# A change to a kernel

A Trainium2 kernel in raw Bass. Each change is traced through the code before it is run; then its result is given, and at the end why.

## The inputs

From the reference program:

~~~python
D_MODEL = 2048
BATCH = 1
SEQ = 256
DEPTH = 2
N_MIXERS = 2
N_GLA_LAYERS = (DEPTH + 1) // 2
N_FOX_LAYERS = DEPTH // 2
GLA_HEADS = 4
GLA_KEY_DIM = D_MODEL // 2
GLA_VAL_DIM = D_MODEL
GLA_HEAD_K = GLA_KEY_DIM // GLA_HEADS
GLA_HEAD_V = GLA_VAL_DIM // GLA_HEADS
GLA_GATE_RANK = 16
GLA_GATE_TEMP = 16.0
GLA_CHUNK = 64
GLA_IN = 2 * GLA_KEY_DIM + 2 * GLA_VAL_DIM + GLA_GATE_RANK
FOX_HEAD_DIM = 128
FOX_HEADS = D_MODEL // FOX_HEAD_DIM
FOX_BLOCK = 128
FOX_IN = 4 * D_MODEL + FOX_HEADS
D_FF = ((8 * D_MODEL + 2) // 3 + 255) // 256 * 256
RMS_EPS = 1e-6
kernel_name = "hybrid_gla_fox_interleaved"
_drawn_inputs = setup_inputs
def setup_inputs(seed: int = 0) -> dict:
    key = jax.random.key(seed)
    ks = jax.random.split(key, 17)
    f32 = jnp.float32
    def nrm(k, shape, scale):
        return jax.random.normal(k, shape, f32) * scale
    D = D_MODEL
    return {
        "x": nrm(ks[0], (BATCH, SEQ, D), 1.0),
        "norm_mix": 1.0 + nrm(ks[1], (DEPTH, D), 0.02),
        "norm_ffn": 1.0 + nrm(ks[2], (DEPTH, D), 0.02),
        "gla_w_in": nrm(ks[3], (N_GLA_LAYERS, D, GLA_IN), D ** -0.5),
        "gla_w_g2": nrm(ks[4], (N_GLA_LAYERS, GLA_GATE_RANK, GLA_KEY_DIM), GLA_GATE_RANK ** -0.5),
        "gla_b_g2": nrm(ks[5], (N_GLA_LAYERS, GLA_KEY_DIM), 0.02),
        "gla_o_gain": 1.0 + nrm(ks[6], (N_GLA_LAYERS, GLA_HEAD_V), 0.02),
        "gla_w_o": nrm(ks[7], (N_GLA_LAYERS, GLA_VAL_DIM, D), GLA_VAL_DIM ** -0.5),
        "fox_w_in": nrm(ks[8], (N_FOX_LAYERS, D, FOX_IN), D ** -0.5),
        "fox_b_f": 1.0 + nrm(ks[9], (N_FOX_LAYERS, FOX_HEADS), 0.1),
        "fox_q_gain": 1.0 + nrm(ks[10], (N_FOX_LAYERS, FOX_HEAD_DIM), 0.02),
        "fox_k_gain": 1.0 + nrm(ks[11], (N_FOX_LAYERS, FOX_HEAD_DIM), 0.02),
        "fox_w_o": nrm(ks[12], (N_FOX_LAYERS, D, D), D ** -0.5),
        "ffn_w_gate": nrm(ks[13], (DEPTH, D, D_FF), D ** -0.5),
        "ffn_w_up": nrm(ks[14], (DEPTH, D, D_FF), D ** -0.5),
        "ffn_w_down": nrm(ks[15], (DEPTH, D_FF, D), D_FF ** -0.5),
    }
def setup_inputs(seed=0):
    import zlib
    import numpy as np
    out = dict(_drawn_inputs(seed))
    spreads = {}
    factors = {'norm_ffn': 3.019,
     'gla_b_g2': 8.0,
     'gla_o_gain': 4.389,
     'fox_b_f': 36.2,
     'fox_q_gain': 32.992,
     'fox_k_gain': 34.592}
    for name, (base, spread) in spreads.items():
        noise = np.random.default_rng([zlib.crc32(name.encode()), seed]).standard_normal(out[name].shape)
        drawn = base * np.exp(spread * noise) if base else spread * noise
        out[name] = __import__('jax').numpy.asarray(drawn.astype(out[name].dtype))
    for name, factor in factors.items():
        out[name] = (out[name] * factor).astype(out[name].dtype)
    return out
~~~

## The kernel

This version passes the check below. Parts that the changes do not touch are left out, as marked.

~~~python
from contextlib import ExitStack
import numpy as np
import concourse.bass as bass
from concourse import mybir
F32 = mybir.dt.float32
F32R = mybir.dt.float32r
U32 = mybir.dt.uint32
ALU = mybir.AluOpType
ACT = mybir.ActivationFunctionType
AX = mybir.AxisListType
P = 128
Q = 32
SLOTS = 4
KC_CHUNK = 2
N = 512
TB = 2
# ... lines 17 to 19 left out
class Lin:
    def __init__(self, base, per=0, reg=None):
        self.base, self.per, self.reg = base, per, reg
    def __add__(self, k):
        return Lin(self.base + k, self.per, self.reg)
    def __mul__(self, k):
        return Lin(self.base * k, self.per * k, self.reg)
    def rounds(self):
        assert self.per % SLOTS == 0
        return Lin(self.base // SLOTS, self.per // SLOTS, self.reg)
    @property
    def v(self):
        return self.base if self.reg is None else self.reg * self.per + self.base
def wait(eng, sem, count):
    if count.reg is not None or count.base > 0:
        eng.wait_ge(sem, count.v)
def build(nc, x, norm_mix, norm_ffn, gla_w_in, gla_w_g2, gla_b_g2, gla_o_gain, gla_w_o,
          fox_w_in, fox_b_f, fox_q_gain, fox_k_gain, fox_w_o, w_gate, w_up, w_down, out):
    S, D = x.shape[1], x.shape[2]
# ... lines 39 to 42 left out
    FT = DFF // N
    HC = DFF // P
    HCH = HC // KC_CHUNK
# ... lines 46 to 49 left out
    GH = D // HV
# ... lines 51 to 55 left out
    C = {}
# ... lines 57 to 69 left out
    SEVEN = 4
    ORDER = [("one", 0, j) for j in range(SEVEN, SEVEN + 6)]
# ... lines 72 to 79 left out
    GU0, GU1 = 3, FT - 1
    GU = GU1 - GU0
    ORDER_GU = [("one", 0, j) for j in range(1, 7)] + [("seven", 0, 0), ("seven", 1, 0), ("one", 0, 7)]         + [("one", 1, j) for j in range(1, CH)]
    def down_step(layer, pp, j):
        return layer * (GU + DT // 2 * SEVEN) + GU + pp * SEVEN + j
    def gate_step(layer, i):
        base = layer * (GU + DT // 2 * SEVEN) - GU0
        return Lin(base + i) if isinstance(i, int) else Lin(base, 1, i)
    def gate_count(layer, i, per=1):
        base = layer * GU - GU0
        return Lin((base + i) * per) if isinstance(i, int) else Lin(base * per, per, i)
    def gate_chunk(c_up, i):
        return Lin(c_up + 2 * CH * i) if isinstance(i, int) else Lin(c_up, 2 * CH, i)
# ... lines 93 to 97 left out
    with ctx:
# ... lines 99 to 111 left out
        raw = sb("raw", [P, SLOTS, KC_CHUNK * N])
# ... lines 113 to 144 left out
        K = 1024
# ... lines 146 to 172 left out
        ac = at("gla_ac", [P, GH, P], 86 * K)
# ... lines 174 to 188 left out
        s_raw = [over(f"sum_raw{i}", [P, 2, 4, P], a) for i, a in enumerate(s_at)]
        s_lo = [over(f"sum_lo{i}", [P, 2, 4, P], a, F32R) for i, a in enumerate(s_at)]
        xt_half = 4 * KC * S // 2
        g_hi = at("gate_diff_hi", [P, 4, N], 36 * K, F32R)
        g_lo = at("gate_diff_lo", [P, 4, N], 80 * K, F32R)
        g_raw, g_sum = at("gate_diff_raw", [P, 4, N], 80 * K), at("gate_product_sums", [P, 4, N], 80 * K)
        xs_hi, xs_lo = (at(f"x_sum_{i}", [P, 4, P], (34 + 44 * (i == "lo")) * K, F32R) for i in ("hi", "lo"))
        xs_raw = at("x_sum_raw", [P, 4, P], 78 * K)
        d_hi = over("diff_hi", [P, 4, N], xt_at + xt_half, F32R)
        d_lo = over("diff_lo", [P, 4, N], xt_at + 3 * xt_half, F32R)
        d_raw = over("diff_raw", [P, 4, N], xt_at + 3 * xt_half)
        u_sum = over("product_sums", [P, 4, N], xt_at + 3 * xt_half)
        c_dram = nc.dram_tensor("minus_c", [FH, S], F32, kind="Internal").ap()
        acc = ctx.enter_context(nc.psum_tensor("acc", [P, 2, TB, N], F32))
        tp = ctx.enter_context(nc.psum_tensor("tp", [P, 4, S], F32))
        wk = ctx.enter_context(nc.psum_tensor("wk", [P, 2, N], F32))
        wk4 = wk[:, :, :].rearrange("p b (f t) -> p (b f) t", t=S)
        landed = [sem(f"chunk_landed_{s}") for s in range(SLOTS)]
        hi_done, lo_done, chunk_used = sem("hi_done"), sem("lo_done"), sem("chunk_used")
# ... lines 208 to 244 left out
        diff_raw, diff_hi, diff_lo, diff_used = (sem("differences_made"), sem("differences_high"),
                                                 sem("differences_low"), sem("seven_products"))
        x_sum_raw, x_sum_hi, x_sum_lo = sem("x_sums_made"), sem("x_sums_high"), sem("x_sums_low")
        diff_part = sem("first_differences_made")
        p1_gate, gate_sums, gate_joined, up_joined = (sem("first_gate_product_read"), sem("gate_sums_made"),
                                                      sem("gate_joined"), sem("up_joined"))
        p1_read, u_made, x_joined = sem("first_product_read"), sem("product_sums_made"), sem("x_joined")
        seven_acc = [tp[:, 2 * i:2 * i + 2, :].rearrange("p a t -> p (a t)") for i in range(2)]             + [wk[:, i, :] for i in range(2)]
        block = ctx.enter_context(nc.Block())
        GAIN_MIX0, GAIN_MIX1, GAIN_FFN0, GAIN_FFN1, GAIN_O, BIAS_G, GAIN_QK = 0, 16, 32, 48, 64, 68, 76
        ROW_LOADS = 5
        @block.sync
        def _(sp):
            def load(src, row, col, c, j):
                slot = j % SLOTS
                wait(sp, lo_done, c + (j - SLOTS + 1))
                sp.dma_start(
                    raw[:, slot, :].rearrange("p (k n) -> p k n", n=N),
                    src[row:row + KC_CHUNK * P, bass.ds(col, N) if not isinstance(col, int) else slice(col, col + N)]
                    .rearrange("(k p) n -> p k n", p=P)).then_inc(landed[slot], 16)
            def project(src, col0, tiles, c0):
                with sp.Fori(0, tiles // 2) as i:
                    for j in range(2 * CH):
                        load(src, j % CH * KC_CHUNK * P, i * (2 * N) + (col0 + j // CH * N),
                             Lin(c0, 2 * CH, i), j)
            def swiglu(layer, c_up, c_down):
                plain = [("one", j // CH, j % CH) for j in range(2 * CH)]
                for i in range(FT):
                    for n, (kind, t, j) in enumerate(ORDER_GU if GU0 <= i < GU1 else plain):
                        load((w_gate, w_up)[t][layer], j * KC_CHUNK * P, i * N, gate_chunk(c_up, i), n)
                for i in range(DT // 2):
                    for n, (kind, t, j) in enumerate(ORDER):
                        load(w_down[layer], j * KC_CHUNK * P, i * (2 * N) + t * N, Lin(c_down + 2 * HCH * i), n)
            def load_x(h):
                s = slice(h * KC_CHUNK * P, (h + 1) * KC_CHUNK * P)
                sp.dma_start(xres[:, :, s], x[0, :, s].rearrange("(b p) n -> p b n", p=P)) \
                    .then_inc(x_landed[h], 16)
            x_before = {0: (0,), 1: (1,), 2: (2,), 3: (3,), 4: (4, 5), 5: (6,), 6: (7,)}
            for j in range(2 * CH):
                for h in x_before.get(j, ()):
                    load_x(h)
                load(gla_w_in[0], j % CH * KC_CHUNK * P, j // CH * N, Lin(C["gla_in"]), j)
# ... lines 287 to 293 left out
            for b in range(TB):
                sp.wait_ge(staged, G["ffn1"] + FT + DT + b)
                sp.dma_start(out[0, b * P:(b + 1) * P, (DT - 1) * N:DT * N], stage[:, b, :]).then_inc(last_stored, 16)
            sp.wait_ge(last_stored, 16 * TB)
        @block.tensor
        def _(pe):
# ... lines 300 to 308 left out
            def tile(pair, c, off, hi, lo, chunks=CH, turn_n=None, mid=None, before=None, ready=None,
                     rows_first=False, second=ident):
                for j in range(chunks):
# ... lines 312 to 324 left out
                    slot = (c.base + off + j) % SLOTS
                    wait(pe, lo_done, c + (off + j + 1))
                    order = [(r, b) for r in range(KC_CHUNK) for b in range(TB)]
                    if rows_first and j == chunks - 1:
                        order = [(r, b) for b in range(TB) for r in range(KC_CHUNK)]
                    for r, b in order:
                        k = j * KC_CHUNK + r
                        wh = w_hi[:, slot, r * N:(r + 1) * N]
                        wl = w_lo[:, slot, r * N:(r + 1) * N]
                        o = acc[:, pair, b, :]
                        xh, xl = hi[:, k, b * P:(b + 1) * P], lo[:, k, b * P:(b + 1) * P]
                        pe.matmul(o, xh, wh, start=(k == 0), stop=False)
                        pe.matmul(o, xh, wl, start=False, stop=False)
                        last = pe.matmul(o, xl, wh, start=False, stop=(k == chunks * KC_CHUNK - 1))
                        if rows_first and j == chunks - 1 and (r, b) == (KC_CHUNK - 1, 0):
# ... lines 340 to 345 left out
            def seven_products(c, n, j, step, first, last, ends, layer):
                a, b = (c + n) % SLOTS, (c + n + 1) % SLOTS
                i, jj = j // 2, j % 2
                k = KC_CHUNK * j
                block0, block1 = slice(0, P), slice(P, S)
                upper, lower = slice(0, N), slice(N, 2 * N)
                pe.wait_ge(lo_done, c + n + 2)
                if first:
                    pe.wait_ge(sum_lo, SEVEN // 2 * (layer + 1))
                three(seven_acc[0], ht_hi[:, k, block0], ht_lo[:, k, block0], w_hi[:, a, upper], w_lo[:, a, upper],
                      first, last)
                three(acc[:, 0, 0, :], ht_hi[:, k + 1, block0], ht_lo[:, k + 1, block0], w_hi[:, a, lower],
# ... lines 358 to 368 stand in the diff
                      d_lo[:, 3, :], False, ends).then_inc(diff_used, 1)
            def gate_up(layer, c_up, i):
                c = gate_chunk(c_up, i)
                step = gate_step(layer, i)
                block0, block1 = slice(0, P), slice(P, S)
                upper, lower = slice(0, N), slice(N, 2 * N)
                for n, (kind, t, j) in enumerate(ORDER_GU):
                    a = (c.base + n) % SLOTS
                    if kind == "seven" and t == 0:
                        b = a + 1
                        wait(pe, lo_done, c + (n + 2))
                        if isinstance(i, int):
                            pe.wait_ge(x_sum_lo, layer + 1)
                        three(seven_acc[0], xt_hi[:, 0, block0], xt_lo[:, 0, block0], w_hi[:, a, upper],
                              w_lo[:, a, upper], True, True)
                        three(acc[:, 0, 0, :], xt_hi[:, 1, block0], xt_lo[:, 1, block0], w_hi[:, a, lower],
# ... lines 385 to 393 stand in the diff
                    elif kind == "one":
                        wait(pe, lo_done, c + (n + 1))
                        for r in range(KC_CHUNK):
                            for b in range(TB):
                                k = KC_CHUNK * j + r
                                rows, cols = slice(b * P, (b + 1) * P), slice(r * N, (r + 1) * N)
                                begins = r == 0 and (n == 0 or (t == 1 and b == 1 and j == 1))
                                last = three(acc[:, t, b, :], xt_hi[:, k, rows], xt_lo[:, k, rows], w_hi[:, a, cols],
                                             w_lo[:, a, cols], begins, j == CH - 1 and r == KC_CHUNK - 1)
                        last.then_inc(chunk_used, 1)
            def down(c, layer, ready):
                for pp in range(DT // 2):
                    c0 = c + pp * 2 * HCH
                    for n, (kind, t, j) in enumerate(ORDER):
                        if kind == "seven":
                            if t == 0:
                                seven_products(c0, n, j, down_step(layer, pp, j), j == 0,
                                               j == SEVEN - 1, n + 1 == LAST0, layer)
                            continue
                        if pp == 0 and t == 0 and j == HCH - 2:
                            pe.wait_ge(tp_hi, ready)
                            pe.wait_ge(tp_lo, ready)
                        slot = (c0 + n) % SLOTS
                        pe.wait_ge(lo_done, c0 + n + 1)
                        ends = (t == 1 and j == HCH - 1) or n == LAST0
                        final = n == 2 * HCH - 1 and layer == 1 and pp == DT // 2 - 1
                        order = [(r, b) for r in range(KC_CHUNK) for b in range(TB)]
                        if final:
                            order = [(r, b) for b in range(TB) for r in range(KC_CHUNK)]
                        for r, b in order:
                            k = KC_CHUNK * j + r
                            rows, cols = slice(b * P, (b + 1) * P), slice(r * N, (r + 1) * N)
                            begins = r == 0 and (n == 0 or (t == 1 and b == 1 and j == SEVEN))
                            last = three(acc[:, t, b, :], ht_hi[:, k, rows], ht_lo[:, k, rows], w_hi[:, slot, cols],
                                         w_lo[:, slot, cols], begins, ends and r == KC_CHUNK - 1)
                            if final and (r, b) == (KC_CHUNK - 1, 0):
# ... lines 430 to 446 left out
            def out_and_ffn(c_o, g_o, c_up, g_up, c_down, g_down, second):
# ... lines 448 to 450 left out
                tile(0, Lin(c_up), 0, xt_hi, xt_lo, turn_n=Lin(g_up - 1))
                tile(1, Lin(c_up), CH, xt_hi, xt_lo)
                with pe.Fori(1, GU0) as i:
                    cc = Lin(c_up, 2 * CH, i)
# ... lines 455 to 457 left out
                gate_up(layer, c_up, GU0)
                with pe.Fori(GU0 + 1, GU1) as i:
                    gate_up(layer, c_up, i)
                for i in range(GU1, FT):
                    tile(0, Lin(c_up + 2 * CH * i), 0, xt_hi, xt_lo)
                    tile(1, Lin(c_up + 2 * CH * i), CH, xt_hi, xt_lo)
                pe.wait_ge(tp_hi, g_up + FT - 1)
                pe.wait_ge(tp_lo, g_up + FT - 1)
                down(c_down, int(g_down is None), g_up + FT)
            def half_turn(h):
# ... lines 468 to 473 left out
                for kk in range(KC_CHUNK):
                    for b in range(TB):
                        k = KC_CHUNK * h + kk
# ... lines 477 to 504 left out
            def z_product(half):
                pe.wait_ge(nr_split, 3)
                pe.wait_ge(g2_lo, 1)
                if half == 1:
                    pe.wait_ge(z_abs, 1)
                    pe.wait_ge(z_min, 1)
                for f in range(4):
                    last = pe.matmul(wk4[:, f, :], w_g2s[:, (4 * half + f) * P:(4 * half + f + 1) * P],
                                     nrS[:, :], start=True, stop=True)
                last.then_inc(z_mm, 1)
            def level_product(m):
                kind = levels[m]
# ... lines 517 to 524 left out
                for b in range(TB if kind == "diag" else 1):
# ... lines 526 to 626 left out
        def _(ac):
            chain = [0]
            def link(ins):
                ins.then_inc(act_chain, 1)
                chain[0] += 1
                ac.wait_ge(act_chain, chain[0])
            def hi(c, j):
                slot = (c.base + j) % SLOTS
                cj = c + j
                wait(ac, landed[slot], cj.rounds() * 16 + 16)
                wait(ac, chunk_used, cj + (1 - SLOTS))
                nc.scalar.activation(w_hi[:, slot, :], raw[:, slot, :], ACT.Copy).then_inc(hi_done, 1)
# ... lines 639 to 656 left out
            def long_tail(c, off):
                with ac.Fori(0, 3) as i:
                    for j in range(SLOTS):
                        hi(Lin(c.base + off + 8, SLOTS, i), j)
                for j in range(20, HCH):
                    hi(c, off + j)
            def sums_hi(i):
                ac.wait_ge(sum_raw, i + 1)
                nc.scalar.activation(s_hi[i % (SEVEN // 2)][:, :, :, :], s_raw[i % (SEVEN // 2)][:, :, :, :],
                                     ACT.Copy).then_inc(sum_hi, 1)
            def read_p1(g):
# ... lines 668 to 675 stand in the diff
                    for n, (kind, t, j) in enumerate(ORDER):
                        if (kind, t) == ("seven", 1):
                            slot = (c0 + n) % SLOTS
                            ac.wait_ge(landed[slot], (c0 + n) // SLOTS * 16 + 16)
                            ac.wait_ge(chunk_used, c0 + n + 1 - SLOTS)
                            nc.scalar.activation(w_hi[:, slot, N:2 * N], raw[:, slot, N:2 * N],
                                                 ACT.Copy).then_inc(hi_done, 1)
                            diff_high(down_step(layer, pp, j))
                        else:
                            hi(Lin(c0), n)
                        if (pp, n) in events:
                            events[pp, n]()
            def gate_up(layer, c_up, i, silu, turn):
                c = gate_chunk(c_up, i)
                for n, (kind, t, j) in enumerate(ORDER_GU):
                    if (kind, t) == ("seven", 1):
                        slot = (c.base + n) % SLOTS
                        wait(ac, landed[slot], (c + n).rounds() * 16 + 16)
# ... lines 694 to 701 stand in the diff
                        wait(ac, diff_used, gate_step(layer, i) + 1)
                        nc.scalar.activation(g_sum[:, 0, :], seven_acc[0], ACT.Copy).then_inc(p1_gate, 1)
                    if n == 14:
                        silu()
                        turn()
            def x_sums_hi(layer):
                ac.wait_ge(x_sum_raw, layer + 1)
                nc.scalar.activation(xs_hi[:, :, :], xs_raw[:, :, :], ACT.Copy).then_inc(x_sum_hi, 1)
            def squares(n, norm, t):
                src = stage[:, :, :] if n is not None else xres[:, :, t * N:(t + 1) * N]
                if n is not None:
                    ac.wait_ge(staged, n + 1)
                elif t:
                    ac.wait_ge(squared, t)
                for b in range(TB):
                    last = nc.scalar.activation(act[:, b, :], src[:, b, :], ACT.Square,
                                                accum_out=sumsq[:, norm, b, t:t + 1])
                last.then_inc(squared, 1)
            def turn_x(n, gain, t, src=tp):
                ac.wait_ge(turned, n + 1)
                for kk in range(4):
                    k = 4 * t + kk
                    last = nc.scalar.activation(xt_hi[:, k, :], src[:, kk, :], ACT.Copy,
                                                scale=gcol[:, gain + k:gain + k + 1])
                last.then_inc(tp_hi, 1)
            def turn_h(n, t):
                wait(ac, turned, n + 1)
                nc.scalar.activation(ht_hi[:, bass.ds(t.v * 4, 4), :] if t.reg is not None
                                     else ht_hi[:, 4 * t.base:4 * t.base + 4, :],
                                     hraw[:, :, :], ACT.Copy).then_inc(tp_hi, 1)
            def turn_y(n, t, gain):
                ac.wait_ge(turned, n + 1)
                if gain is None:
                    nc.scalar.activation(yt_hi[:, 4 * t:4 * t + 4, :], tp[:, :, :], ACT.Copy).then_inc(tp_hi, 1)
                    return
                for kk in range(4):
                    last = nc.scalar.activation(yt_hi[:, 4 * t + kk, :], tp[:, kk, :], ACT.Copy,
                                                scale=gcol[:, gain + kk:gain + kk + 1])
                last.then_inc(tp_hi, 1)
            def scaled(dst, pair, used, scale, func, done, free=None):
# ... lines 742 to 744 left out
                for b in range(TB):
                    last = nc.scalar.activation(dst(b), acc[:, pair, b, :], func,
                                                scale=scale[:, b:b + 1])
                last.then_inc(done, 1)
            def narrow_split(src, hl, which):
                ac.wait_ge(narrow_landed[which], 16)
                nc.scalar.activation(hl[:, :], src[:, :], ACT.Copy).then_inc(narrow_hi, 1)
            def narrow_read(which):
                ac.wait_ge(narrow_mm, which + 1)
                nc.scalar.activation(narrow[:, :], wk[0:R, 0, 0:S], ACT.Copy)
                nc.scalar.activation(narrow_low[:, :], wk[Q:Q + R, 0, 0:S], ACT.Copy).then_inc(narrow_out, 1)
            def out_and_ffn(c_o, g_o, c_up, g_up, c_down, g_down, norm, first, first_turn, after):
# ... lines 757 to 761 left out
                def silu(i):
                    count = i if isinstance(i, int) else 0
                    reg = i is not None and not isinstance(i, int)
                    wait(ac, chunk_used, Lin(c_up + CH, 2 * CH, i) if reg else Lin(c_up + (2 * count + 1) * CH))
# ... lines 766 to 772 left out
                tile(Lin(c_up), 0, lambda: squares(g_o + 3, norm, 3), lambda: turn_x(g_o + 3, gain, 3))
                layer = int(g_down is None)
                tile(Lin(c_up), CH, lambda: silu(None), lambda: x_sums_hi(layer))
                for i in range(1, 1 + SEVEN // 2):
                    cc = Lin(c_up + i * 2 * CH)
# ... lines 778 to 780 left out
                assert GU0 == 1 + SEVEN // 2
                def silu_joined(i):
                    wait(ac, gate_joined, gate_count(layer, i) + 1)
# ... lines 784 to 787 left out
                gate_up(layer, c_up, GU0, lambda: silu_joined(GU0), lambda: turn_h(Lin(g_up - 1 + GU0), Lin(GU0 - 1)))
                with ac.Fori(GU0 + 1, GU1) as i:
                    gate_up(layer, c_up, i, lambda: silu_joined(i), lambda: turn_h(Lin(g_up - 1, 1, i), Lin(-1, 1, i)))
                for i in range(GU1, FT):
                    cc = Lin(c_up + i * 2 * CH)
# ... lines 793 to 802 left out
                down(c_down, layer, events)
            def load_narrow(dst, src, which):
                ac.wait_ge(pad_made, 1 + which)
                ac.dma_start(dst[:, 0:KC * NW].rearrange("p (k r) -> p k r", r=NW)[:, :, 0:R],
                             src.rearrange("(k p) r -> p k r", p=P)).then_inc(narrow_landed[which], 16)
# ... lines 808 to 813 left out
            def load_rows(r0, src):
                ac.dma_start(grow[r0:r0 + src.shape[0], :], src) \
# ... lines 816 to 818 left out
            link(nc.scalar.activation(act[:, 0, 0:2], nhalf[:, 0:2], ACT.Copy))
            def small_loads(j):
# ... lines 821 to 823 left out
                elif j == 1:
# ... lines 825 to 827 left out
                elif j == 2:
                    load_narrow(wn, gla_w_in[0][:, 2 * KD + 2 * D:2 * KD + 2 * D + R], 0)
                elif j == 3:
# ... lines 831 to 842 left out
            c0 = Lin(C["gla_in"])
            def gla_rstd():
# ... lines 845 to 847 left out
                nc.scalar.activation(grstd[:, 1:2], wk[:, 1, 1:2], ACT.Copy).then_inc(grstd_ready, 1)
# ... lines 849 to 860 left out
            def gate_weights():
                ac.wait_ge(small_landed, 64)
                nc.scalar.activation(w_g2s[:, :], w_g2[:, :], ACT.Copy).then_inc(g2_hi, 1)
            def z_read(half):
                ac.wait_ge(z_mm, half + 1)
# ... lines 866 to 952 left out
            def scale_k(t):
# ... lines 954 to 958 left out
                nc.scalar.activation(s, s, ACT.Copy, scale=gqk[:, 0:1]).then_inc(k_scaled, 1)
# ... lines 960 to 989 left out
            def prob_read(h0):
                for h in (h0, h0 + 1):
                    ac.wait_ge(prob_turned, h + 1)
                    src = tp[:, 2 * (h % 2):2 * (h % 2) + 2, :].rearrange("p a t -> p (a t)")
                    nc.scalar.activation(pT[:, h, :], src[:, 0:3 * P], ACT.Copy).then_inc(pT_done, 1)
# ... lines 995 to 1003 left out
            def empty1(t):
                if t < DT:
                    scaled(lambda b: fv[:, b, t * N:(t + 1) * N], t % 2, Lin(C_FV + (t + 1) * CH), rstd[:, 2, :],
                           ACT.Copy, fv_done)
# ... lines 1008 to 1019 left out
        def _(ve):
            chain = [0]
            def link(ins):
                ins.then_inc(dve_chain, 1)
                chain[0] += 1
                ve.wait_ge(dve_chain, chain[0])
            def lo(c, j):
                slot = (c.base + j) % SLOTS
                wait(ve, hi_done, c + (j + 1))
                nc.vector.tensor_tensor(w_lo[:, slot, :], raw[:, slot, :], w_hi[:, slot, :].bitcast(F32),
                                        ALU.subtract).then_inc(lo_done, 1)
            def tile(c, off, empty=None, turned_tile=None, mid=None, chunks=CH, late=None, swaps=None, after_8=None,
                     swapped_tile=None):
                for j in range(8):
                    lo(c, off + j)
# ... lines 1035 to 1046 left out
                if chunks > CH:
                    if after_8 is not None:
                        after_8()
                    with ve.Fori(0, 3) as i:
                        for j in range(SLOTS):
                            lo(Lin(c.base + off + 8, SLOTS, i), j)
                    for j in range(20, HCH):
                        lo(c, off + j)
            def add_x(n, m, pair, used, t, saved):
# ... lines 1056 to 1061 left out
                nc.vector.tensor_tensor(stage[:, :, :], acc[:, pair, :, :], xres[:, :, t * N:(t + 1) * N],
                                        ALU.add).then_inc(staged, 1)
            def turn_x(n, gain, t, src=tp):
                ve.wait_ge(tp_hi, n + 1)
                for kk in range(4):
                    k = 4 * t + kk
                    last = nc.vector.scalar_tensor_tensor(
                        out=xt_lo[:, k, :], in0=src[:, kk, :], scalar=gcol[:, gain + k:gain + k + 1],
                        in1=xt_hi[:, k, :].bitcast(F32), op0=ALU.mult, op1=ALU.subtract)
                last.then_inc(tp_lo, 1)
            QUADS = [(i, j) for i in range(4) for j in range(4)]
            def swap_h(n, first, count):
# ... lines 1074 to 1077 left out
                src = stage[:, :, :].rearrange("p b (k c) -> p b k c", c=P)
                dst = hraw[:, :, :].rearrange("p k (b t) -> p b k t", t=P)
                for i, j in QUADS[first:first + count]:
                    last = nc.vector.transpose(dst[32 * j:32 * j + 32, :, :, 32 * i:32 * i + 32],
                                               src[32 * i:32 * i + 32, :, :, 32 * j:32 * j + 32])
                if first + count == len(QUADS):
                    last.then_inc(turned, 1)
            def turn_h(n, t):
                wait(ve, turned, n + 1)
                wait(ve, tp_hi, n + 1)
                s = bass.ds(t.v * 4, 4) if t.reg is not None else slice(4 * t.base, 4 * t.base + 4)
                nc.vector.tensor_tensor(ht_lo[:, s, :], hraw[:, :, :], ht_hi[:, s, :].bitcast(F32),
                                        ALU.subtract).then_inc(tp_lo, 1)
            def sums(i):
                src = hraw[:, :, :].rearrange("p (j r) (b t) -> p j r b t", r=KC_CHUNK, t=P)
                a11, a12, a21, a22 = (src[:, :, r, b, :] for b in range(TB) for r in range(KC_CHUNK))
# ... lines 1094 to 1096 left out
                nc.vector.tensor_tensor(dst[:, :, 2, :], a11, a21, ALU.subtract)
                link(nc.vector.tensor_tensor(dst[:, :, 0, :], a21, a22, ALU.add))
                link(nc.vector.tensor_tensor(dst[:, :, 1, :], dst[:, :, 0, :], a11, ALU.subtract))
                nc.vector.tensor_tensor(dst[:, :, 3, :], a12, dst[:, :, 1, :], ALU.subtract).then_inc(sum_raw, 1)
            def sums_lo(i):
# ... lines 1102 to 1104 left out
                nc.vector.tensor_tensor(s_lo[ii][:, :, :, :], s_raw[ii][:, :, :, :], s_hi[ii][:, :, :, :].bitcast(F32),
                                        ALU.subtract).then_inc(sum_lo, 1)
            def x_sums(layer):
                x4 = hraw[:, 0:KC_CHUNK, :]
                link(nc.vector.tensor_tensor(x4, xt_hi[:, 0:KC_CHUNK, :].bitcast(F32),
                                             xt_lo[:, 0:KC_CHUNK, :].bitcast(F32), ALU.add))
                a11, a12, a21, a22 = (hraw[:, r, b * P:(b + 1) * P] for b in range(TB) for r in range(KC_CHUNK))
                nc.vector.tensor_tensor(xs_raw[:, 2, :], a11, a21, ALU.subtract)
                link(nc.vector.tensor_tensor(xs_raw[:, 0, :], a21, a22, ALU.add))
                link(nc.vector.tensor_tensor(xs_raw[:, 1, :], xs_raw[:, 0, :], a11, ALU.subtract))
                nc.vector.tensor_tensor(xs_raw[:, 3, :], a12, xs_raw[:, 1, :], ALU.subtract).then_inc(x_sum_raw, 1)
            def x_sums_low(layer):
                ve.wait_ge(x_sum_raw, layer + 1)
                ve.wait_ge(x_sum_hi, layer + 1)
                nc.vector.tensor_tensor(xs_lo[:, :, :], xs_raw[:, :, :], xs_hi[:, :, :].bitcast(F32),
                                        ALU.subtract).then_inc(x_sum_lo, 1)
            def gate_up(layer, c_up, i, hidden, turn, swap):
                c = gate_chunk(c_up, i)
                step = gate_step(layer, i)
# ... lines 1124 to 1152 stand in the diff
                        swap(2 * (n - 3) if n < 6 else 2 * (n - 5))
                    if n == 12:
                        wait(ve, p1_gate, gate_count(layer, i) + 1)
                        nc.vector.tensor_tensor(g_sum[:, 2, :], seven_acc[2], g_sum[:, 0, :],
                                                ALU.add).then_inc(gate_sums, 1)
                    if n == 13:
# ... lines 1159 to 1164 left out
                                                ALU.add).then_inc(gate_sums, 1)
                        wait(ve, chunk_used, c + 9)
                        nc.vector.tensor_tensor(act[:, :, :], acc[:, 0, :, :], g_sum[:, 0:2, :],
                                                ALU.add).then_inc(gate_joined, 1)
                    if n == 14:
                        turn()
# ... lines 1171 to 1183 stand in the diff
                p1, p5, p6, p7 = seven_acc
                x = [[xres[:, b, (t + i) * N:(t + i + 1) * N] for b in range(TB)] for i in range(2)]
                u = [u_sum[:, i, :] for i in range(4)]
                if part == 0:
                    ve.wait_ge(p1_read, g + 1)
                    nc.vector.tensor_tensor(x[0][0], x[0][0], u[0], ALU.add).then_inc(x_joined, 1)
                    nc.vector.tensor_tensor(u[0], p6, u[0], ALU.add).then_inc(u_made, 1)
                elif part == 1:
# ... lines 1192 to 1194 left out
                elif part == 2:
# ... lines 1196 to 1200 left out
                    nc.vector.tensor_tensor(x[1][0], x[1][0], u[2], ALU.add).then_inc(x_joined, 1)
                    nc.vector.tensor_tensor(x[1][1], x[1][1], u[3], ALU.add).then_inc(x_joined, 1)
                    ve.wait_ge(x_joined, 4 * g + 4)
            def down(c, layer, events):
                for pp in range(DT // 2):
                    c0 = c + pp * 2 * HCH
# ... lines 1207 to 1222 stand in the diff
                            events[pp, n]()
            def turn_y(n, t, gain):
                ve.wait_ge(tp_hi, n + 1)
                if gain is None:
                    nc.vector.tensor_tensor(yt_lo[:, 4 * t:4 * t + 4, :], tp[:, :, :],
                                            yt_hi[:, 4 * t:4 * t + 4, :].bitcast(F32),
                                            ALU.subtract).then_inc(tp_lo, 1)
                    return
                for kk in range(4):
                    k = 4 * t + kk
                    last = nc.vector.scalar_tensor_tensor(
                        out=yt_lo[:, k, :], in0=tp[:, kk, :], scalar=gcol[:, gain + kk:gain + kk + 1],
                        in1=yt_hi[:, k, :].bitcast(F32), op0=ALU.mult, op1=ALU.subtract)
                last.then_inc(tp_lo, 1)
            def narrow_split(src, hl, which):
                ve.wait_ge(narrow_hi, which + 1)
                w, v = (t[:, 0:KC * NW].rearrange("p (k r) -> p k r", r=NW) for t in (src, hl))
                nc.vector.tensor_tensor(v[:, :, Q:Q + R], w[:, :, 0:R], v[:, :, 0:R].bitcast(F32),
                                        ALU.subtract).then_inc(narrow_lo, 1)
# ... lines 1242 to 1246 left out
            def out_and_ffn(c_o, g_o, c_up, g_up, c_down, g_down, m, norm, first, first_turn, saved):
# ... lines 1248 to 1256 left out
                def hidden(i):
                    wait(ve, chunk_used, Lin(c_up + (i.base + 1) * 2 * CH, i.per * 2 * CH, i.reg))
# ... lines 1259 to 1269 left out
                tile(Lin(c_up), 0, lambda: add_o(3), lambda: turn_x(g_o + 3, gain, 3))
                tile(Lin(c_up), CH, mid=lambda: x_sums(norm // 2))
# ... lines 1272 to 1275 left out
                tile(Lin(c_up), 2 * CH, lambda: hidden(Lin(0)), swaps=gate_swaps(Lin(g_up)))
# ... lines 1277 to 1280 left out
                tile(Lin(c_up), 3 * CH, None, lambda: turn_sums(Lin(g_up), 0), swaps=up_swaps(Lin(g_up)))
                x_sums_low(layer)
                for i in range(2, 1 + SEVEN // 2):
                    sums_lo(layer * (SEVEN // 2) + i - 2)
                    n = Lin(g_up - 1 + i)
                    tile(Lin(c_up + i * 2 * CH), 0, lambda: hidden(Lin(i - 1)), swaps=gate_swaps(n))
                    tile(Lin(c_up + i * 2 * CH), CH, None, lambda: turn_sums(n, i - 1), swaps=up_swaps(n))
                sums_lo(layer * (SEVEN // 2) + SEVEN // 2 - 1)
                def hidden_joined(i):
                    end = gate_chunk(c_up, i)
                    wait(ve, chunk_used, end)
                    wait(ve, gate_sums, gate_count(layer, i, 3))
# ... lines 1293 to 1296 left out
                    wait(ve, up_joined, gate_count(layer, i))
# ... lines 1298 to 1302 left out
                gate_up(layer, c_up, GU0, lambda: hidden(Lin(GU0 - 1)), lambda: turn_h(Lin(g_up - 1 + GU0), Lin(GU0 - 1)),
                        lambda first: swap_h(Lin(g_up - 1 + GU0), first, 2))
                with ve.Fori(GU0 + 1, GU1) as i:
                    gate_up(layer, c_up, i, lambda: hidden_joined(i), lambda: turn_h(Lin(g_up - 1, 1, i), Lin(-1, 1, i)),
                            lambda first: swap_h(Lin(g_up - 1, 1, i), first, 2))
                for i in range(GU1, FT):
                    cc = Lin(c_up + 2 * CH * i)
                    n = Lin(g_up - 1 + i)
                    tile(cc, 0, lambda: hidden_joined(i) if i == GU1 else hidden(Lin(i - 1)), swaps=gate_swaps(n))
                    tile(cc, CH, None, lambda: turn_h(n, Lin(i - 1)), swaps=up_swaps(n))
                events = {}
                def swapped(n, pp, at):
                    for i, where in enumerate(at):
# ... lines 1316 to 1322 left out
                for t, pp, n in ((0, 0, DONE + 4), (1, 1, 2), (2, 1, DONE + 4)):
                    used = c_down + (t + 1) * HCH if t % 2 else c_down + (t // 2) * 2 * HCH + LAST0 + 1
# ... lines 1325 to 1331 left out
                down(c_down, layer, events)
# ... lines 1333 to 1335 left out
            c0 = Lin(C["gla_in"])
            def half_x(h):
                ve.wait_ge(half_hi, h + 1)
                for kk in range(KC_CHUNK):
                    k = KC_CHUNK * h + kk
                    last = nc.vector.scalar_tensor_tensor(
                        out=xt_lo[:, k, :], in0=tp[:, 2 * (h % 2) + kk, :],
                        scalar=gcol[:, GAIN_MIX0 + k:GAIN_MIX0 + k + 1], in1=xt_hi[:, k, :].bitcast(F32),
                        op0=ALU.mult, op1=ALU.subtract)
                last.then_inc(half_lo, 1)
            def swap_qk(t, first, count):
# ... lines 1347 to 1349 left out
                src = stage[:, :, :].rearrange("p b (k c) -> p b k c", c=P)
                dst = (qT if t < QT else kT)[:, f:f + 4, :].rearrange("p k (b t) -> p b k t", t=P)
                for i, j in QUADS[first:first + count]:
                    last = nc.vector.transpose(dst[32 * j:32 * j + 32, :, :, 32 * i:32 * i + 32],
                                               src[32 * i:32 * i + 32, :, :, 32 * j:32 * j + 32])
# ... lines 1355 to 1367 left out
            def narrow_T_read():
# ... lines 1369 to 1376 left out
                nc.vector.tensor_tensor(nrS[2 * Q:2 * Q + R, :], nrT[:, :], nrS[0:R, :].bitcast(F32),
                                        ALU.subtract).then_inc(nr_split, 1)
                ve.wait_ge(g2_hi, 1)
                s = slice(Q, Q + R)
                nc.vector.tensor_tensor(w_g2s[s, :], w_g2[s, :], w_g2s[s, :].bitcast(F32), ALU.subtract).then_inc(g2_lo, 1)
            def z_read(half):
                ve.wait_ge(z_mm, half + 1)
                ve.wait_ge(z_abs, half + 1)
# ... lines 1385 to 1389 left out
            def gate_u():
# ... lines 1391 to 1393 left out
                nc.vector.scalar_tensor_tensor(out=bT[:, :, :], in0=uu[:, :, :], scalar=1.0, in1=absz[:, :, :],
                                               op0=ALU.subtract, op1=ALU.subtract).then_inc(u_done, 1)
# ... lines 1396 to 1399 left out
            def running_sums():
# ... lines 1401 to 1411 left out
                nc.vector.tensor_tensor(dec[:, :, P:S], gtot[:, :, 1:2].to_broadcast([P, GF, P]), bT[:, :, P:S],
                                        ALU.subtract).then_inc(b_done, 1)
# ... lines 1414 to 1433 left out
            def keep(m):
# ... lines 1435 to 1438 left out
                if m:
                    src = wk[:, 0, :].rearrange("p (h t) -> p h t", h=GH)
# ... lines 1441 to 1498 left out
            def swap_heads(t, first):
                if first == 0:
                    ve.wait_ge(fqk_staged, t + 1)
                src = stage[:, :, :].rearrange("p b (k c) -> p b k c", c=P)
# ... lines 1503 to 1522 left out
            def minus_c():
                ve.wait_ge(la_done, 2)
                nc.vector.tensor_tensor_scan(fz[:, 1, :], fz[:, 2, :], fz[:, 0, :], 0.0, ALU.add,
                                             ALU.subtract).then_inc(c_ready, 1)
# ... lines 1527 to 1597 left out
            for b in range(TB):
# ... lines 1599 to 1601 left out
                else:
                    ve.wait_ge(chunk_used, C["down1"] + DT * HCH)
# ... lines 1604 to 1606 left out
        def _(po):
            chain = [0]
            def link(ins):
                ins.then_inc(pool_chain, 1)
                chain[0] += 1
                po.wait_ge(pool_chain, chain[0])
# ... lines 1613 to 1656 left out
            nc.gpsimd.tensor_tensor(dec[:, :, 0:P], bT[:, :, P - 1:P].to_broadcast([P, GF, P]), bT[:, :, 0:P],
                                    ALU.subtract).then_inc(d_done, 1)
# ... lines 1659 to 1702 left out
            nc.gpsimd.tensor_tensor(fz[:, 0, :], fz[:, 0, :], fz[:, 4, :], ALU.subtract).then_inc(la_done, 1)
# ... lines 1704 to 1741 left out
~~~

## The check

Each version is built for the chip and then run in the instruction-level simulator with its race detector on. The run must end, and the outputs must be finite and agree with the reference within bounds. A version can fail by a data race, a semaphore race, a deadlock, NaN or inf, wrong values, a read of memory that it has not written, or a refusal by the build. The simulator fills memory that was never written with NaN and refuses most reads of bytes that still belong to an earlier tile. The race detector takes semaphore waits and drains, with what follows from them, as order. Queue order serves between TensorE's matmuls and transposes, except in the row-tile case below; on another engine it does not order a compute instruction's write after an earlier compute instruction's read, whatever the distance. It also counts as data races, when nothing orders them, two engines on one PSUM bank and 32-partition quadrant, reads included; two matmuls from different row tiles of one tiling mode into one bank and quadrant; and two Pool instructions in which different Q7 cores both read or both write the same 16 partitions, the cores being counted from each operand's start partition. A wait on an engine's compute instruction covers its earlier compute instructions. Most reads of SBUF or PSUM bytes last written under another tensor's name are refused, padding included.

## Change 1, to the kernel above

~~~diff
--- before.py
+++ after.py
@@ -358,11 +358,12 @@
                       w_lo[:, a, lower], False, ends).then_inc(chunk_used, 1)
                 three(acc[:, 1, 0, :], s_hi[i][:, jj, 3, :], s_lo[i][:, jj, 3, :], w_hi[:, b, lower],
                       w_lo[:, b, lower], first, False).then_inc(chunk_used, 1)
-                pe.wait_ge(diff_lo, step + 1)
+                pe.wait_ge(diff_lo, 2 * step + 1)
                 three(seven_acc[1], s_hi[i][:, jj, 0, :], s_lo[i][:, jj, 0, :], d_hi[:, 0, :], d_lo[:, 0, :],
                       first, last)
                 three(seven_acc[3], s_hi[i][:, jj, 2, :], s_lo[i][:, jj, 2, :], d_hi[:, 1, :], d_lo[:, 1, :],
                       first, last)
+                pe.wait_ge(diff_lo, 2 * step + 2)
                 three(seven_acc[2], s_hi[i][:, jj, 1, :], s_lo[i][:, jj, 1, :], d_hi[:, 2, :], d_lo[:, 2, :],
                       first, last)
                 three(acc[:, 0, 1, :], ht_hi[:, k + 1, block1], ht_lo[:, k + 1, block1], d_hi[:, 3, :],
@@ -385,9 +386,10 @@
                               w_lo[:, a, lower], False, False).then_inc(chunk_used, 1)
                         three(acc[:, 1, 0, :], xs_hi[:, 3, :], xs_lo[:, 3, :], w_hi[:, b, lower],
                               w_lo[:, b, lower], True, False).then_inc(chunk_used, 1)
-                        wait(pe, diff_lo, step + 1)
+                        wait(pe, diff_lo, (step + 1) * 2 + (-1))
                         three(seven_acc[1], xs_hi[:, 0, :], xs_lo[:, 0, :], g_hi[:, 0, :], g_lo[:, 0, :], True, True)
                         three(seven_acc[3], xs_hi[:, 2, :], xs_lo[:, 2, :], g_hi[:, 1, :], g_lo[:, 1, :], True, True)
+                        wait(pe, diff_lo, (step + 1) * 2)
                         three(seven_acc[2], xs_hi[:, 1, :], xs_lo[:, 1, :], g_hi[:, 2, :], g_lo[:, 2, :], True, True)
                         three(acc[:, 0, 1, :], xt_hi[:, 1, block1], xt_lo[:, 1, block1], g_hi[:, 3, :],
                               g_lo[:, 3, :], False, False).then_inc(diff_used, 1)
@@ -668,8 +670,10 @@
                 ac.wait_ge(diff_used, down_step(g // (DT // 2), g % (DT // 2), SEVEN - 1) + 1)
                 nc.scalar.activation(u_sum[:, 0, :], seven_acc[0], ACT.Copy).then_inc(p1_read, 1)
             def diff_high(step):
-                ac.wait_ge(diff_raw, step + 1)
-                nc.scalar.activation(d_hi[:, :, :], d_raw[:, :, :], ACT.Copy).then_inc(diff_hi, 1)
+                for half in range(2):
+                    two = slice(2 * half, 2 * half + 2)
+                    ac.wait_ge(diff_raw, 2 * step + 1 + half)
+                    nc.scalar.activation(d_hi[:, two, :], d_raw[:, two, :], ACT.Copy).then_inc(diff_hi, 1)
             def down(c, layer, events):
                 for pp in range(DT // 2):
                     c0 = c + pp * 2 * HCH
@@ -694,8 +698,10 @@
                         wait(ac, chunk_used, c + (n + 1 - SLOTS))
                         nc.scalar.activation(w_hi[:, slot, N:2 * N], raw[:, slot, N:2 * N],
                                              ACT.Copy).then_inc(hi_done, 1)
-                        wait(ac, diff_raw, gate_step(layer, i) + 1)
-                        nc.scalar.activation(g_hi[:, :, :], g_raw[:, :, :], ACT.Copy).then_inc(diff_hi, 1)
+                        for half in range(2):
+                            two = slice(2 * half, 2 * half + 2)
+                            wait(ac, diff_raw, (gate_step(layer, i) + 1) * 2 + (half - 1))
+                            nc.scalar.activation(g_hi[:, two, :], g_raw[:, two, :], ACT.Copy).then_inc(diff_hi, 1)
                     else:
                         hi(c, n)
                     if n == 12:
@@ -1124,29 +1130,30 @@
                 sums = gate_count(layer, i, 3)
                 for n, (kind, t, j) in enumerate(ORDER_GU):
                     a = (c.base + n) % SLOTS
+                    if kind == "one" or t == 0:
+                        lo(c, n)
                     if (kind, t) == ("seven", 0):
                         b = a + 1
-                        wait(ve, landed[a], (c + n).rounds() * 16 + 16)
                         wait(ve, landed[b], (c + (n + 1)).rounds() * 16 + 16)
                         wait(ve, diff_used, step)
                         two = raw[:, b, :].rearrange("p (r n) -> p r n", n=N)
                         nc.vector.tensor_tensor(g_raw[:, 0:2, :], two, raw[:, a:b + 1, 0:N],
-                                                ALU.subtract).then_inc(diff_part, 1)
-                        wait(ve, diff_part, gate_count(layer, i, 2) + 1)
+                                                ALU.subtract).then_inc(diff_raw, 1)
+                        wait(ve, diff_raw, (step + 1) * 2 + (-1))
                         nc.vector.tensor_tensor(g_raw[:, 2, :], raw[:, b, N:2 * N], g_raw[:, 0, :],
                                                 ALU.subtract).then_inc(diff_part, 1)
-                        wait(ve, diff_part, gate_count(layer, i, 2) + 2)
+                        wait(ve, diff_part, step + 1)
                         nc.vector.tensor_tensor(g_raw[:, 3, :], raw[:, a, N:2 * N], g_raw[:, 2, :],
                                                 ALU.subtract).then_inc(diff_raw, 1)
                     if (kind, t) == ("seven", 1):
                         wait(ve, hi_done, c + (n + 1))
                         nc.vector.tensor_tensor(w_lo[:, a, N:2 * N], raw[:, a, N:2 * N],
                                                 w_hi[:, a, N:2 * N].bitcast(F32), ALU.subtract).then_inc(lo_done, 1)
-                        wait(ve, diff_hi, step + 1)
-                        nc.vector.tensor_tensor(g_lo[:, :, :], g_raw[:, :, :], g_hi[:, :, :].bitcast(F32),
-                                                ALU.subtract).then_inc(diff_lo, 1)
-                    else:
-                        lo(c, n)
+                        for half in range(2):
+                            pair = slice(2 * half, 2 * half + 2)
+                            wait(ve, diff_hi, (step + 1) * 2 + (half - 1))
+                            nc.vector.tensor_tensor(g_lo[:, pair, :], g_raw[:, pair, :], g_hi[:, pair, :].bitcast(F32),
+                                                    ALU.subtract).then_inc(diff_lo, 1)
                     if n == 2:
                         hidden()
                     if n in (3, 4, 5, 8, 9, 10, 11, 12):
@@ -1171,13 +1178,15 @@
             def differences(c, n, step):
                 a, b = (c + n) % SLOTS, (c + n + 1) % SLOTS
                 assert b == a + 1
-                ve.wait_ge(landed[a], (c + n) // SLOTS * 16 + 16)
                 ve.wait_ge(landed[b], (c + n + 1) // SLOTS * 16 + 16)
                 if step:
                     ve.wait_ge(diff_used, step)
                 two = raw[:, b, :].rearrange("p (r n) -> p r n", n=N)
-                link(nc.vector.tensor_tensor(d_raw[:, 0:2, :], two, raw[:, a:b + 1, 0:N], ALU.subtract))
-                link(nc.vector.tensor_tensor(d_raw[:, 2, :], raw[:, b, N:2 * N], d_raw[:, 0, :], ALU.subtract))
+                nc.vector.tensor_tensor(d_raw[:, 0:2, :], two, raw[:, a:b + 1, 0:N], ALU.subtract).then_inc(diff_raw, 1)
+                ve.wait_ge(diff_raw, 2 * step + 1)
+                nc.vector.tensor_tensor(d_raw[:, 2, :], raw[:, b, N:2 * N], d_raw[:, 0, :],
+                                        ALU.subtract).then_inc(diff_part, 1)
+                ve.wait_ge(diff_part, step + 1)
                 nc.vector.tensor_tensor(d_raw[:, 3, :], raw[:, a, N:2 * N], d_raw[:, 2, :],
                                         ALU.subtract).then_inc(diff_raw, 1)
             def join(g, t, part):
@@ -1207,16 +1216,19 @@
                     for n, (kind, t, j) in enumerate(ORDER):
                         step = down_step(layer, pp, j)
                         if (kind, t) == ("seven", 0):
+                            lo(Lin(c0), n)
                             differences(c0, n, step)
-                        if (kind, t) == ("seven", 1):
+                        elif (kind, t) == ("seven", 1):
                             slot = (c0 + n) % SLOTS
                             ve.wait_ge(hi_done, c0 + n + 1)
                             nc.vector.tensor_tensor(w_lo[:, slot, N:2 * N], raw[:, slot, N:2 * N],
                                                     w_hi[:, slot, N:2 * N].bitcast(F32),
                                                     ALU.subtract).then_inc(lo_done, 1)
-                            ve.wait_ge(diff_hi, step + 1)
-                            nc.vector.tensor_tensor(d_lo[:, :, :], d_raw[:, :, :], d_hi[:, :, :].bitcast(F32),
-                                                    ALU.subtract).then_inc(diff_lo, 1)
+                            for half in range(2):
+                                pair = slice(2 * half, 2 * half + 2)
+                                ve.wait_ge(diff_hi, 2 * step + 1 + half)
+                                nc.vector.tensor_tensor(d_lo[:, pair, :], d_raw[:, pair, :], d_hi[:, pair, :].bitcast(F32),
+                                                        ALU.subtract).then_inc(diff_lo, 1)
                         else:
                             lo(Lin(c0), n)
                         if (pp, n) in events:
~~~

### Trace

1. The hunks in order.
 - PE `seven_products`: one `diff_lo` wait becomes two, `2 * step + 1` and `2 * step + 2`, before the `d_hi`/`d_lo` planes 0–1 and 2–3.
 - PE `gate_up`: the same for `g_hi`/`g_lo`, thresholds as `Lin` values.
 - ACT `diff_high`: one copy of four planes becomes two of two planes, each incrementing `diff_hi`, waiting on `diff_raw`.
 - ACT `gate_up`: the same for `g_hi`.
 - DVE `gate_up`: `lo(c, n)` moves to the top of the body for "one" and ("seven", 0); the `landed[a]` wait goes; `diff_raw` is incremented twice and `diff_part` once per step; `g_lo` is made in halves.
 - DVE `differences`: the `landed[a]` wait and two `link` calls go, replaced by `diff_raw` and `diff_part`.
 - DVE `down`: `lo(Lin(c0), n)` is issued before `differences`; `if` becomes `elif`; `d_lo` in halves.

2. Counts, gate side. `gate_step(0, 3)` has base `-GU0`, so 0 at i=3. PE waits `(0+1)*2-1 = 1`, then 2. ACT waits `diff_raw` at 1 and 2, DVE waits `diff_hi` at 1 and 2. In the loop, `Lin(-3, 1, i)` gives base `(-3+1)*2-1 = -5`, per 2; at i=4 this is 3, which is `2*1+1`. `Lin.__mul__` and `__add__` both support the expressions, and `wait` issues for a register count. The last register trip, i=FT-2, has step GU-1 and thresholds 2·GU-1 and 2·GU. Consistent.

3. Counts, down side. `down_step(0, 0, 0) = GU`; `2*GU+1` follows directly on the 2·GU left by the gate loop. `diff_part` is now one per step on both sides, so `step + 1` is GU+1 there. Both producers are on DVE, in a single issue order. For layer 1 the base is GU + DT//2·4, where layer 0 stopped. No count disagrees.

4. Halves that alias. `g_raw` and `g_lo` both start at 80·K, `d_raw` and `d_lo` share `xt_at + 3 * xt_half`. Could the write of `g_lo[:, 0:2]` overtake a reader of `g_raw[:, 0:2]`? Its readers are the ACT copy of half 0, covered by `diff_hi` at `2*step+1`, and the DVE subtraction that makes plane 2, covered by the wait on `diff_part` at `step + 1` before plane 3. ACT's half 1 reads planes 2–3, a disjoint range. Plane 2 is read when plane 3 is made; plane 3's completion is `diff_raw` at `2*step+2`, which ACT waits for before `diff_hi` reaches its second value. Ordered.

5. PE reads. After `diff_lo` at `2*step+1` it uses planes 0 and 1 of hi and lo; after `2*step+2`, planes 2 and 3. `diff_hi` is implied by `diff_lo`. New operands are SBUF slices on ACT and DVE, which are legal forms already in use.

6. The removed `landed[a]` wait. Does DVE still know that raw slot a has landed? `lo` waits on `hi_done` at c+n+1, and ACT's `hi` issued that copy after `wait(ac, landed[slot], ...)`. With `lo(c, n)` now ahead, the landing of chunk n is known transitively. Chunk n+1 keeps its own `landed[b]` wait. This suspicion closes.

7. Could the moved `lo` block? At n=6 it needs `hi_done` c+7, which ACT gives once `chunk_used` has c+3. PE reaches that through ones 0–2, whose `lo` results precede. ACT's chunk 7 waits `chunk_used` c+4, also earlier ones. No cycle appears.

8. What does `lo_done` release? In the sync block, `load` does `wait(sp, lo_done, c + (j - SLOTS + 1))` and then `sp.dma_start(raw[:, slot, :]...`. That is the only wait in it. For chunk n+4, which goes to the same slot as chunk n, the threshold is c+n+1: exactly the increment of `lo(c, n)`. So `lo_done` is the signal that raw slot a may be overwritten.

9. Before the change, in ("seven", 0) the three subtractions reading `raw[:, a, ...]` were issued before `lo(c, n)` in the `else` branch, and completion of `lo` covers DVE's earlier instructions. After the change the order is `lo(c, n)` first, then `raw[:, a:b+1, 0:N]` read into planes 0–1, and later `raw[:, a, N:2 * N]` read into plane 3.

10. By numbers, layer 0, i=3, with c.base a multiple of 4 (`b = a + 1` at n=6 is consistent with a=2, b=3). `lo(c, 6)` brings `lo_done` to c+7. SP's load j=10 goes to slot 10 % 4 = 2 and waits for c + (10-4+1) = c+7. Its DMA then writes all of `raw[:, 2, :]`. DVE at that moment may still be waiting for `landed[3]` or `diff_used`, or making plane 0. Nothing on SP waits for `diff_raw`, `diff_part` or a later `lo_done`: chunk 7's `lo` gives c+8, which guards slot 3 only.

11. Does SP's earlier traffic delay it? Loads 7, 8 and 9 wait for c+4, c+5 and c+6, all satisfied before c+7. Nothing there orders the DMA after the DVE reads. The later middle trips repeat the pattern with c advanced by 2·CH.

12. Slot b: chunk 7's load successor, j=11, waits for c+8, incremented by the ("seven", 1) subtraction, issued after all three difference instructions. Slot 3 stays safe; only slot a is exposed.

13. `down` has the same fault: `lo(Lin(c0), n)` then `differences(c0, n, step)`, while `load(w_down...)` for n+4 waits only for c0+n+1.

14. Forecast. Counts, halves and aliasing hold; the early `lo_done` frees raw slot a while plane 0–1 and plane 3 reads of it are still to come. The DMA's write and the DVE reads have no semaphore path between them on any schedule, so the race detector should report it at the first joined gate tile, before any wrong value could reach the output comparison.

Verdict before the run: it fails with a data race (chance of passing: 4 in 100).

### Result

The version failed with a data race.

~~~text
RaceCondition: Single-core race (core 0)
WRITE(raw) without proper synchronization with prior op READ(raw) which is DVE instruction #502, but this WRITE is only synchronized with DVE instructions through #501. The current op is SDMA packets on HWDGE queue of SP (qSPDynamicHW) engines 0,1,2,3,4,5,6,7,8,9,10,11,12,13,14,15 (#194 on engine 0).
Prior Instruction I-14324 : DVE TensorTensor wait:S[chunk_landed_3]>=736 out=[dt.float32@gate_diff_raw_94_set:[[2048, 128], [1, 1024]]] in=[dt.float32@raw_set+3072:[[4096, 128], [1, 1024]], dt.float32@raw_set+2048:[[4096, 128], [1024, 2], [1, 512]]] op=AluOpType.subtract  update:S[differences_made]++1
Current Instruction I-535 :  SP DMACopy wait:S[lo_done]>=183 out=[dt.float32@raw_set+2048:[[4096, 128], [512, 2], [1, 512]]] in=[dt.float32@in_ffn_w_up_dram_set+2885120:[[5632, 128], [720896, 2], [1, 512]]] queue=qSPDynamicHW mode=Copy oob_is_err=True cce_op=AluOpType.bypass single_packet=False ant_dge_precooked=True  update:S[chunk_landed_2]+=16
~~~

## Trying a fix

Step 10 found it: `lo_done` 183 is c+7 with c = 176. It releases load 10, into `raw+2048` (slot 2), while DVE #502, the plane 0–1 subtraction behind `chunk_landed_3` 736, still reads; #501 is `lo`. Step 13 names the same slip in `down`.

~~~diff
--- before.py
+++ after.py
@@ -1131,8 +1131,9 @@
                 for n, (kind, t, j) in enumerate(ORDER_GU):
                     a = (c.base + n) % SLOTS
-                    if kind == "one" or t == 0:
+                    if kind == "one":
                         lo(c, n)
                     if (kind, t) == ("seven", 0):
                         b = a + 1
+                        wait(ve, landed[a], (c + n).rounds() * 16 + 16)
                         wait(ve, landed[b], (c + (n + 1)).rounds() * 16 + 16)
                         wait(ve, diff_used, step)
@@ -1146,4 +1147,5 @@
                         nc.vector.tensor_tensor(g_raw[:, 3, :], raw[:, a, N:2 * N], g_raw[:, 2, :],
                                                 ALU.subtract).then_inc(diff_raw, 1)
+                        lo(c, n)
                     if (kind, t) == ("seven", 1):
                         wait(ve, hi_done, c + (n + 1))
@@ -1179,4 +1181,5 @@
                 a, b = (c + n) % SLOTS, (c + n + 1) % SLOTS
                 assert b == a + 1
+                ve.wait_ge(landed[a], (c + n) // SLOTS * 16 + 16)
                 ve.wait_ge(landed[b], (c + n + 1) // SLOTS * 16 + 16)
                 if step:
@@ -1217,6 +1220,6 @@
                         step = down_step(layer, pp, j)
                         if (kind, t) == ("seven", 0):
+                            differences(c0, n, step)
                             lo(Lin(c0), n)
-                            differences(c0, n, step)
                         elif (kind, t) == ("seven", 1):
                             slot = (c0 + n) % SLOTS
~~~

With `lo` after plane 3, its `lo_done` increment covers all three subtractions, so load n+4 follows every read of slot a. The restored `landed[a]` waits replace the landing knowledge that the early `lo` gave. The `lo_done` order and counts stay as they were, and the halves keep their own counts. The remaining risk is a second fault in the halved `diff_raw`, `diff_hi` and `diff_lo` handshakes, hidden so far; the recounted thresholds and aliases agree. Chance of passing: 90 in 100.

The patched version passed the check.

The pass confirms that moving `lo` behind the plane 3 subtraction closes the reported race; the patched version was not run on a chip. This cures the fault. It gives up the early `lo`, so the low half of chunk n again follows the differences, and the dropped `landed[a]` waits; both handshakes by halves stay. No run tested the `down` hunk or the restored waits alone, so neither is proven by itself.

## Why change 1 failed

The deciding rule is the code's: the semaphore that frees a slot must follow its last read. `load` waits on `lo_done` alone before it refills a raw slot. In the kernel before the change `lo` stood in the `else` after the differences, so `lo_done` covered their reads. A chip is exposed too: no semaphore orders this DMA against the DVE read, and the Trainium skill's architecture page calls unsynced access to one memory a real hazard.

The trace in hindsight. Steps 8 to 10 decided it: the threshold c+7, slot 2 and load j = 10 hold.

Step 9 is false in "the three subtractions reading `raw[:, a, ...]`": two read slot a; the plane 2 one reads `raw[:, b, N:2 * N]` and plane 0. Step 10 is false in "or `diff_used`" at layer 0, i = 3: the step is `Lin(0)`, for which `wait` issues nothing. The `landed[3]` wait is there.

Step 13 names `down` as a second site; its order list is partly left out, and the message does not reach it. The patched version mends it as well. That version keeps the half counts and aliasing of steps 2 to 5, and its pass settles them for the check.

To carry over. When an instruction whose semaphore frees a buffer slot is moved earlier, list every other reader of that slot and check that each read is still ordered before the refilling DMA by something that DMA waits for.
